# A change to a kernel

A Trainium2 kernel in raw Bass. Each change is traced through the code before it is run; then its result is given, and at the end why.

## The inputs

From the reference program:

~~~python
D_MODEL = 1024
BATCH = 1
SEQ = 256
DEPTH = 2
CTX_LEN = 256
GRID_W = 64
MIX_WIDTH = D_MODEL
A_WIDTH = MIX_WIDTH // 2
A_GROUPS = 4
A_GROUP_CH = A_WIDTH // A_GROUPS
A_CHUNK = 128
NA_HEADS = 8
NA_HEAD_DIM = (MIX_WIDTH - A_WIDTH) // NA_HEADS
NA_WIDTH = NA_HEADS * NA_HEAD_DIM
NA_WIN_ROWS = 8
NA_WIN_COLS = 16
O_NA_Q = 2 * A_WIDTH
O_NA_K = O_NA_Q + NA_WIDTH
O_NA_V = O_NA_K + NA_WIDTH
AB_IN_WIDTH = O_NA_V + NA_WIDTH
FN_WIDTH = MIX_WIDTH // 2
FN_GROUPS = 4
FN_GROUP_CH = FN_WIDTH // FN_GROUPS
GLA_HEADS = 4
GLA_VAL_WIDTH = MIX_WIDTH - FN_WIDTH
GLA_KEY_WIDTH = GLA_VAL_WIDTH // 2
GLA_DK = GLA_KEY_WIDTH // GLA_HEADS
GLA_DV = GLA_VAL_WIDTH // GLA_HEADS
GLA_LOW_RANK = 16
GLA_GATE_TEMP = 16.0
GLA_CHUNK = 64
O_Q = FN_WIDTH
O_K = O_Q + GLA_KEY_WIDTH
O_V = O_K + GLA_KEY_WIDTH
O_G = O_V + GLA_VAL_WIDTH
O_A = O_G + GLA_VAL_WIDTH
CD_IN_WIDTH = O_A + 2 * GLA_LOW_RANK
FFN_HIDDEN = -(-8 * D_MODEL // (3 * 256)) * 256
ROPE_BASE = 10000.0
RMS_EPS = 1e-6
def setup_inputs(seed=0):
    out = dict(first_inputs(seed))
    for name, value in second_inputs(seed + 1).items():
        if name != "x":
            out[name + "_2"] = value
    return out
def setup_inputs(seed=0):
    import zlib
    import numpy as np
    out = dict(_drawn_inputs(seed))
    spreads = {}
    factors = {'ab_sgu_norm_w': 4.17,
     'ab_sgu_b': 4.471,
     'ab_rel_bias': 4.228,
     'cd_decay_b_fwd': 5.575,
     'cd_decay_b_bwd': 6.329,
     'cd_head_norm_w': 4.107,
     'ev_ckv_gain_2': 6.802,
     'ev_sinks_2': 52.553,
     'od_pe_k_2': 37.632,
     'od_pe_v_2': 4.453}
    for name, (base, spread) in spreads.items():
        noise = np.random.default_rng([zlib.crc32(name.encode()), seed]).standard_normal(out[name].shape)
        drawn = base * np.exp(spread * noise) if base else spread * noise
        out[name] = jnp.asarray(drawn.astype(out[name].dtype))
    for name, factor in factors.items():
        out[name] = (out[name] * factor).astype(out[name].dtype)
    return out
~~~

## The kernel

This version passes the check below. Parts that the changes do not touch are left out, as marked.

~~~python
from contextlib import ExitStack
import math
import numpy as np
import concourse.bass as bass
from concourse import mybir
F32 = mybir.dt.float32
U32 = mybir.dt.uint32
F32R = mybir.dt.float32r
ALU = mybir.AluOpType
ACT = mybir.ActivationFunctionType
AX_X = mybir.AxisListType.X
P = 128
D = 1024
DC = D // P
SEQ = 256
CTX = 256
TT = SEQ + CTX
# ... lines 18 to 25 left out
TILES = 16
SLOT = TILES * P
RING = 6
# ... lines 29 to 50 left out
SLOTS_ADA = 16 * DC // TILES
ADA_FIRST = [(0, n) for n in range(16, 40)]
# ... lines 53 to 59 left out
AB_AT = SLOTS_ADA
# ... lines 61 to 71 left out
    def up(self, name, n=1):
        self.count[name] = self.count.get(name, 0) + n
        v = self.count[name]
        return v + self.i * self.per[name] if self.i is not None and name in self.per else v
    def enter(self, i, per):
        self.i, self.per, self.before = i, per, dict(self.count)
# ... lines 78 to 83 left out
def build(nc, stream, ada_stream, c_rows, small, x_t, ctx_t, mem_t, ab_bias, sgu, t5_bias, band_bias, cmp_bias, out):
    with ExitStack() as ctx:
        def sb(name, cols, dt=F32):
            return ctx.enter_context(nc.sbuf_tensor(name, [P, cols], dt))
        sems = {}
        def sem(name):
            if name not in sems:
                sems[name] = ctx.enter_context(nc.semaphore(name))
            return sems[name]
        with ExitStack() as plain:
            ring, hs, arena = (plain.enter_context(nc.sbuf_tensor(name, [P, cols], F32)) for name, cols in (
                ("ring", RING * SLOT),
                ("h_normed", DC * TT),
                ("arena", ARENA)))
        ring_part, hs_part = sb("ring_part", RING * SLOT, F32R), sb("h_part", DC * TT, F32R)
        arena_part = sb("arena_part", ARENA, F32R)
# ... lines 100 to 108 left out
        PS = [ctx.enter_context(nc.psum_tensor(f"bank{i}", [P, 512], F32)) for i in range(BANKS)]
        xv = xs[:, :].rearrange("p (c t) -> p c t", c=DC)
        hv = hs[:, :].rearrange("p (c t) -> p c t", c=DC)
# ... lines 112 to 118 left out
        ident, ones = small_at("ident"), small_at("ones")
        def area(at, cols, pattern=None, **dims):
            assert at + cols <= ARENA, (at, cols)
            v = arena[:, at:at + cols]
            return v.rearrange(pattern, **dims) if pattern else v
        def part_area(at, cols, pattern=None, **dims):
            v = arena_part[:, at:at + cols]
            return v.rearrange(pattern, **dims) if pattern else v
# ... lines 127 to 139 left out
        sqv = area(0, DC * TT, "p (c t) -> p c t", c=DC)
        ada_row = area(4096, 2048)
        CHUNK = 1024
        rows_first, rows_late = (area(at, 2048, "p (s k) -> p s k", s=2) for at in (20320, 17920))
        junk_first, junk_late = area(10240, CHUNK), area(19968, CHUNK)
        chunks_first = [area(22368 + CHUNK * i, CHUNK) for i in range(FIRST_RING)]
        chunks_late = [area(20992 + CHUNK * i, CHUNK) for i in range(LATE_RING)]
        uT = area(0, 2048, "p (g t) -> p g t", g=4)
        v_tok = area(2048, 2048, "p (t c) -> p t c", t=4)
# ... lines 149 to 164 stand in the diff
        act_low = part_area(4096, 2048, "p (f t) -> p f t", f=FB)
        act_high = part_area(6144, 2048, "p (f t) -> p f t", f=FB)
        down_acc = area(8192, 4096, "p (c t) -> p c t", c=DC)
        silu_buf = [area(12288 + 512 * i, 512) for i in range(2)]
        slot_high = [part_area(13312 + SLOT * i, SLOT) for i in range(2)]
# ... lines 170 to 261 left out
        def full(b):
            return sem(f"bank_full{b}")
        def free(b):
            return sem(f"bank_free{b}")
        class Book(Tally):
# ... lines 267 to 279 left out
            def next_bank(self):
                b = self.round % BANKS
                self.round += 1
                return self.fill(b)
# ... lines 284 to 302 left out
            def filled(self):
                return self._nth(self.turn - 1) + 1
# ... lines 305 to 326 left out
        class Weights:
            def __init__(self, book):
                self.book, self.t, self.i, self.per = book, 0, None, 0
            def landed(self):
# ... lines 331 to 334 left out
                self.book.eng.wait_ge(sem(f"slot_landed{n % RING}"), v)
# ... lines 336 to 356 left out
        def products(book, w, n_out, rhs, cols, kc=DC, ready=None):
            pair = []
            if ready:
# ... lines 360 to 363 left out
                both, _ = w.tiles(TILES)
# ... lines 365 to 395 left out
        def sum_pe(book, name, at, cols, chunks=DC):
# ... lines 397 to 403 left out
        def root_act(book, cols, eps_at, n=D, to=None):
            b = book.next_bank()
            book.eng.wait_ge(full(b), book.filled())
# ... lines 407 to 415 left out
        def squares_act(book, cols, ready, sq=None):
            sq = sqv if sq is None else sq
            for c in range(DC):
                ready(c)
                nc.scalar.activation(sq[:, c, 0:cols], xv[:, c, 0:cols], ACT.Square).then_inc(sem("squared"), 1)
# ... lines 421 to 429 left out
        def rms_dve(book, l, m, sides, rooted=False):
            if not rooted:
                root_dve(book, SEQ * sides)
            for c in range(DC):
                for s in range(sides):
                    t = slice(SEQ * s, SEQ * (s + 1))
                    nc.vector.scalar_tensor_tensor(hv[:, c, t], xv[:, c, t], scalev[:, l, m, c, s:s + 1],
                                                   rstd[:, t], ALU.mult, ALU.mult).then_inc(sem("scaled"), 1)
        def residual_dve(book, l, m, sides, between=None):
            for c in range(DC):
                b = book.next_bank()
                book.eng.wait_ge(full(b), book.filled())
                for s in range(sides):
                    t = slice(SEQ * s, SEQ * (s + 1))
                    last = nc.vector.scalar_tensor_tensor(xv[:, c, t], PS[b][:, t], gain(l, m, c, s), xv[:, c, t],
# ... lines 445 to 449 left out
        def ln_pe(book, ready):
            b = book.next_bank()
            book.eng.wait_ge(free(b), book.emptied())
            for c in range(DC):
                ready(c)
                m = nc.tensor.matmul(PS[b][:, X2], ones, xv[:, c, X2], start=c == 0, stop=c == DC - 1)
            m.then_inc(full(b), 1)
            sum_pe(book, "squared", lambda c: sqv[:, c, X2], SEQ)
        def ln_act(book, n):
            b = book.next_bank()
            book.eng.wait_ge(full(b), book.filled())
            nc.scalar.activation(mean[:, :], PS[b][:, X2], ACT.Identity, scale=1.0 / D).then_inc(free(b), 1)
            for c in range(DC):
                book.eng.wait_ge(sem("centred"), book.up("centred"))
                nc.scalar.activation(sqv[:, c, X2], xv[:, c, X2], ACT.Square).then_inc(sem("squared"), 1)
# ... lines 465 to 469 left out
        def ln_residual_dve(book, between=None):
            for c in range(DC):
                b = book.next_bank()
                book.eng.wait_ge(full(b), book.filled())
# ... lines 474 to 480 left out
        def low_dve(low, value, high):
            return nc.vector.tensor_tensor(low, value, high.bitcast(F32), ALU.subtract)
        def split_slot(book, n, i, used=None, per=RING):
            if used is not None:
                book.eng.wait_ge(sem("slots_used"), used if i is None else used + i * per)
            landed = 16 * (n // RING + 1)
            book.eng.wait_ge(sem(f"slot_landed{n % RING}"), landed if i is None else landed + i * (16 * per // RING))
            at, high = slice(n % RING * SLOT, (n % RING + 1) * SLOT), slot_high[n % 2]
            round_dve(book, high, ring[:, at])
            low_dve(ring_part[:, at], ring[:, at], high).then_inc(sem("slot_split"), 1)
        def slot_high_act(book, n, highs, fresh=False):
# ... lines 492 to 503 stand in the diff
            shift_high_act(book, l, m, sides, in_high)
        def shift_high_act(book, l, m, sides, high):
            for c in range(DC):
                for s in range(sides):
                    t = slice(SEQ * s, SEQ * (s + 1))
                    book.eng.wait_ge(sem("scaled"), book.up("scaled"))
                    nc.scalar.activation(high[:, c, t], hv[:, c, t], ACT.Identity, bias=shift(l, m, c, s))\
                        .then_inc(sem("in_high"), 1)
        def rms_split_dve(book, l, m, sides, high=None, rooted=False):
# ... lines 513 to 515 left out
            for c in range(DC + 1):
                for s in range(sides):
                    t = slice(SEQ * s, SEQ * (s + 1))
                    if c < DC:
                        nc.vector.scalar_tensor_tensor(hv[:, c, t], xv[:, c, t], scalev[:, l, m, c, s:s + 1],
                                                       rstd[:, t], ALU.mult, ALU.mult).then_inc(sem("scaled"), 1)
                for s in range(sides):
                    t = slice(SEQ * s, SEQ * (s + 1))
                    if c:
                        book.eng.wait_ge(sem("in_high"), book.up("in_high"))
                        ins = nc.vector.scalar_tensor_tensor(h_part[:, c - 1, t], hv[:, c - 1, t],
                                                             shift(l, m, c - 1, s),
                                                             high[:, c - 1, t].bitcast(F32), ALU.add, ALU.subtract)
                if c:
                    ins.then_inc(sem("in_split"), 1)
        def ln_act_split(book, n):
            b = book.next_bank()
            book.eng.wait_ge(full(b), book.filled())
            nc.scalar.activation(mean[:, :], PS[b][:, X2], ACT.Identity, scale=1.0 / D).then_inc(free(b), 1)
            for c in range(DC):
                book.eng.wait_ge(sem("centred"), book.up("centred"))
                nc.scalar.activation(sqv[:, c, X2], xv[:, c, X2], ACT.Square).then_inc(sem("squared"), 1)
# ... lines 538 to 561 left out
                                                   in_high[:, c - 1, X2].bitcast(F32), ALU.add, ALU.subtract)                        .then_inc(sem("in_split"), 1)
        def split_product(book, w, out_ap, high, low, start, stop, tile=None, highs=None):
            first = w.t % TILES == 0 if tile is None else tile == 0
            if first:
# ... lines 566 to 572 stand in the diff
                m.then_inc(sem("slots_used"), 1)
            nc.tensor.matmul(out_ap, w_high, low, start=False, stop=False)
            return nc.tensor.matmul(out_ap, w_low, high, start=False, stop=stop)
        def split_products(book, w, n_out, high, low, cols, highs, ready="in_split"):
# ... lines 577 to 580 left out
            for k in range(DC):
                book.eng.wait_ge(sem(ready), book.up(ready))
                for n, b in enumerate(pair):
                    m = split_product(book, w, PS[b][:, 0:cols], high[:, k, 0:cols], low[:, k, 0:cols],
                                      k == 0, k == DC - 1, tile=n * DC + k, highs=highs)
# ... lines 586 to 588 left out
            more_split_products(book, w, n_out - 2, high, low, cols, highs)
        def more_split_products(book, w, n_out, high, low, cols, highs):
            for n in range(n_out):
                b = book.next_bank()
                book.eng.wait_ge(free(b), book.emptied())
                for k in range(DC):
                    m = split_product(book, w, PS[b][:, 0:cols], high[:, k, 0:cols], low[:, k, 0:cols],
                                      k == 0, k == DC - 1, highs=highs)
                m.then_inc(full(b), 1)
        def split_token_products(book, w, high, low, tiles, highs, n=2):
            banks = []
            for t in range(tiles):
                banks.append(book.next_bank())
                book.eng.wait_ge(free(banks[-1]), book.emptied())
            per = DC // n
            for k in range(DC):
# ... lines 605 to 611 stand in the diff
                    m = nc.tensor.matmul(PS[b][:, :], x_high, w_high, start=k == 0, stop=False)
                    if j == 0 and t == 0:
                        m.then_inc(sem("slots_used"), 1)
                    nc.tensor.matmul(PS[b][:, :], x_high, w_low, start=False, stop=False)
                    m = nc.tensor.matmul(PS[b][:, :], x_low, w_high, start=False, stop=k == DC - 1)
# ... lines 617 to 620 left out
        def ffn_block_pe(book, w, low, cols, nf, first_use=False):
            pair = []
            if first_use:
                for _ in range(2):
                    pair.append(book.next_bank())
                    book.eng.wait_ge(free(pair[-1]), book.emptied())
                for k in range(DC):
                    book.eng.wait_ge(sem("in_split"), book.up("in_split"))
                    for n, b in enumerate(pair):
# ... lines 630 to 650 left out
        def ffn_block_act(book, cols, nf):
            for f in range(nf):
# ... lines 653 to 655 left out
                book.eng.wait_ge(full(b), book.filled())
# ... lines 657 to 659 left out
        def ffn_block_dve(book, cols, nf, n, i, ahead, between=None):
            todo = list(range(n + 2, n + ahead))
            for f in range(nf):
# ... lines 663 to 665 left out
                book.eng.wait_ge(full(b), book.filled())
# ... lines 667 to 671 left out
                low_dve(low, act_buf[:, 0:cols], high).then_inc(sem("act_split"), 1)
# ... lines 673 to 676 left out
            for c in range(DC):
                b = book.next_bank()
                book.eng.wait_ge(full(b), book.filled())
# ... lines 680 to 745 left out
        def attention_pe(book, steps):
            turned, outs = {}, []
            for what, a in order(len(steps)):
                units = steps[a]["units"]
                if what == "S":
# ... lines 751 to 753 left out
                    for u, m, (to, q, k) in by_turns([unit["scores"] for unit in units]):
                        ins = nc.tensor.matmul(to, q, k, start=True, stop=True)
                        if m == len(units[u]["scores"]) - 1:
                            ins.then_inc(full(score_bank(units[u]["n"])), 1)
                elif what == "T":
                    book.eng.wait_ge(sem("probs_ready"), book.up("probs_ready"))
                    turned[a] = []
                    for unit in units:
# ... lines 762 to 764 left out
                        for j, e in enumerate(unit["turns"]):
                            ins = nc.tensor.transpose(PS[b][:, j * P:(j + 1) * P], e, ident)
                        ins.then_inc(full(b), 1)
                elif steps[a]["outs"]:
# ... lines 769 to 774 left out
                    for u, m, (to, v, p, first, last) in by_turns(values if steps[a]["halves"] else [sum(values, [])]):
                        ins = nc.tensor.matmul(to, v, p, start=first, stop=last)
                    ins.then_inc(full(b), 1)
            return outs[-2:]
        def attention_act(book, steps):
            for what, a in order(len(steps)):
                st = steps[a]
                units = st["units"]
                if what == "S":
                    book.eng.wait_ge(sem("scores_ready"), book.up("scores_ready"))
                    segs, per = st["segs"], st["n"] // len(units)
                    for u, unit in enumerate(units):
                        b = book.fill(score_bank(unit["n"]))
                        for n in range(u * per, u * per + per):
# ... lines 789 to 791 left out
                            ins = nc.scalar.activation(segs[:, n, :], src, ACT.Exp,
# ... lines 793 to 795 left out
                        if unit["direct"] is not None:
                            ins.then_inc(free(b), 1)
                    if st["joint"]:
                        ins = nc.scalar.activation(segs, segs, ACT.Exp)
                    if units[-1]["direct"] is None:
                        ins.then_inc(sem("exp_ready"), 1)
                elif what == "T":
                    for u, unit in enumerate(units):
# ... lines 804 to 806 left out
                        book.eng.wait_ge(full(b), book.filled())
                        cols = P * len(unit["turns"])
                        dst = pt_buf[unit["n"] % 4] if st["keep"] is None else st["keep"][u]
                        nc.scalar.activation(dst[:, 0:cols], PS[b][:, 0:cols], ACT.Copy).then_inc(free(b), 1)
                elif st["outs"]:
                    b = book.fill(out_bank(a))
                    book.eng.wait_ge(full(b), book.filled())
                    for dst, src in st["outs"]:
                        ins = nc.scalar.activation(dst, src, ACT.Copy)
                    ins.then_inc(free(b), 1)
        def attention_dve(book, steps):
# ... lines 818 to 842 left out
            for what, a in order(len(steps)):
                st = steps[a]
                units, segs, n = st["units"], st["segs"], st["n"]
                if what == "S":
# ... lines 847 to 852 left out
                    for u, unit in enumerate(units):
                        b = book.fill(score_bank(unit["n"]))
                        taken.append(book.turn - 1)
                        book.eng.wait_ge(full(b), book.filled())
# ... lines 857 to 859 left out
                        if unit["direct"] is not None:
                            ins = nc.vector.tensor_reduce(least[:, u * per:u * per + per], unit["direct"], AX_X, ALU.max,
                                                          negate=True)
                            continue
                        for dst, src, bias in unit["fills"]:
                            if bias is None:
                                ins = nc.vector.tensor_scalar(dst, src, st["scale"], None, ALU.mult)
                            else:
                                ins = nc.vector.scalar_tensor_tensor(dst, src, st["scale"], bias, ALU.mult, ALU.add)
                        ins.then_inc(free(b), 1)
                    if st["direct"]:
                        st["exp_turns"] = taken
                        ins.then_inc(sem("dve_step"), 1)
# ... lines 873 to 875 left out
                    else:
# ... lines 877 to 881 left out
                        ins = nc.vector.tensor_reduce(least, st["maxed"], AX_X, ALU.max, negate=True)
                        if st["joint"]:
                            ins.then_inc(sem("dve_step"), 1)
                            step_done()
                            w = segs.shape[2]
                            ins = nc.vector.tensor_tensor(
                                segs, segs, least.rearrange("p (n o) -> p n o", o=1).broadcast_to([P, n, w]), ALU.add)
                        ins.then_inc(sem("scores_ready"), 1)
# ... lines 890 to 893 left out
                elif what == "T":
                    for unit in units:
                        b = book.fill(turned_bank(unit["n"]))
                        turned[unit["n"]] = book.turn - 1
                        if st["copy_dve"]:
                            book.eng.wait_ge(full(b), book.filled())
# ... lines 900 to 1009 left out
        def nsa_steps():
# ... lines 1011 to 1026 left out
            for t, heads in ((1, 1), (0, 2)):
                for i0 in range(0, 8, heads):
# ... lines 1029 to 1054 left out
                    steps.append(step(a, units, 4 * heads, nk, 64 ** -0.5,
                                      [(hv[:, i0:i0 + heads, t * P:(t + 1) * P], bank_at(o, heads, P))], gate=gate))
# ... lines 1057 to 1059 left out
        def _(pe):
            bk = Book(pe)
            w = Weights(bk)
            h_all = lambda k: hv[:, k, :]
            h_x = lambda k: hv[:, k, 0:SEQ]
# ... lines 1065 to 1078 left out
            sums, b = bk.next_bank(), bk.next_bank()
            def ada_products(k):
                rows, first = w.tiles(TILES)
                for j in range(4):
                    m = nc.tensor.matmul(PS[b][32 * j:32 * j + 2, :], silu_c[:, 2 * k:2 * k + 2],
                                         rows[:, j * 512:(j + 1) * 512], start=k == 0, stop=k == DC - 1)
                    if first and j == 0:
# ... lines 1086 to 1102 stand in the diff
                    nc.tensor.matmul(columns, rows, ident[0:2, 0:2], start=True, stop=True)
                else:
                    m = nc.tensor.transpose(columns, rows, ident[0:2, 0:2])
            m.then_inc(full(b), 1)
            split_products(bk, w, 4, ab_high, h_part, TT, ab_slot_high)
            split_token_products(bk, w, ab_high, h_part, 4, ab_slot_high)
            more_split_products(bk, w, 8, ab_high, h_part, TT, ab_slot_high)
            split_token_products(bk, w, ab_high, h_part, 4, ab_slot_high)
            pe.wait_ge(sem("ab_landed"), 48)
# ... lines 1112 to 1122 left out
            split_products(bk, w, DC, mixed_high, h_part, TT, out_slot_high, ready="mixed_split")
            sum_pe(bk, "squared", lambda c: sq_out[:, c, :], TT)
            ffn_pe(bk, w, h_part, TT)
            sum_pe(bk, "squared", lambda c: sqv[:, c, :], TT)
# ... lines 1127 to 1131 left out
            token_products(bk, w, lambda k, t: hv[:, k, t * P:(t + 1) * P], 4)
# ... lines 1133 to 1135 left out
            for k in range(DC):
                m = nc.tensor.matmul(PS[b][0:32, :], low[:, k, :], hv[:, k, :], start=k == 0, stop=k == DC - 1)
# ... lines 1138 to 1266 left out
            nc.tensor.matmul(PS[b][:, X2], ones, c_sq, start=True, stop=True).then_inc(full(b), 1)
# ... lines 1268 to 1377 left out
            nc.tensor.matmul(PS[b][:, 16:24], ones, e_one[:, 1, :], start=False, stop=True).then_inc(full(b), 1)
# ... lines 1379 to 1407 left out
            with nc.tensor.Fori(0, times) as i:
                bk.enter(i, MOE_BANKS, {"picked": 2, "moe_split": SLOTS_EXPERT})
                at_slot = 0
                def project(b):
# ... lines 1412 to 1414 left out
                    for k in range(DC):
                        if k % 4 == 0:
                            pe.wait_ge(sem("moe_split"), bk.up("moe_split"))
                            where, w_high = moe_slot(at_slot)
# ... lines 1419 to 1437 left out
                def down(f_blk, ready):
                    nonlocal at_slot
                    pe.wait_ge(*bk.freed(ready))
                    for n in range(2):
# ... lines 1442 to 1446 left out
                        where, w_high = moe_slot(at_slot)
                        at_slot += 1
                        for f in range(FB):
                            at = f * 512
                            high, low = w_high[:, at:at + 512], ring_part[:, where.start + at:where.start + at + 512]
# ... lines 1452 to 1489 left out
        def _(act):
            bk = Book(act)
            def to(dst, func=ACT.Copy, rows=slice(0, P), cols=TT, scale=1.0):
                b = bk.next_bank()
                act.wait_ge(full(b), bk.filled())
                nc.scalar.activation(dst, PS[b][rows, 0:cols], func, scale=scale).then_inc(free(b), 1)
            act.wait_ge(sem("small_landed"), 16)
            nc.scalar.activation(silu_c[:, :], small_at("c2"), ACT.Silu).then_inc(sem("silu_c_ready"), 1)
            act.wait_ge(sem("x_landed"), 32)
            squares_act(bk, TT, lambda c: None)
# ... lines 1500 to 1506 stand in the diff
            def silu_rows(rows, times):
# ... lines 1508 to 1516 stand in the diff
                if g == 1:
                    slot_high_act(bk, AB_AT + 2, ab_slot_high)
            slot_high_act(bk, AB_AT + 3, ab_slot_high)
            slot_high_act(bk, AB_AT + 4, ab_slot_high)
# ... lines 1521 to 1523 left out
            slot_high_act(bk, AB_AT + 5, ab_slot_high)
# ... lines 1525 to 1530 left out
            for c in range(4):
                to(qT[:, c, :])
                if c == 1:
# ... lines 1534 to 1549 stand in the diff
            last = lambda c: act.wait_ge(*bk.freed(bk.turn - DC + c))
            added = lambda c: act.wait_ge(sem("ffn_added"), bk.up("ffn_added"))
            act.wait_ge(sem("mod_ready"), 2)
            rms_split_act(bk, 0, 1, 2, last, sq_out)
# ... lines 1554 to 1565 left out
            def mem_out(layer):
                for c in range(4):
                    to(mem_keys[layer][:, c, :], cols=SEQ)
                for t in range(2):
                    b = bk.next_bank()
                    act.wait_ge(full(b), bk.filled())
                    nc.scalar.activation(mem_values[layer][:, t, :, :], PS[b][:, :].rearrange("p (j e) -> p j e", j=2),
                                         ACT.Copy).then_inc(free(b), 1)
# ... lines 1574 to 1601 left out
            for g in range(4):
                to(hv[:, g, X2], cols=SEQ)
# ... lines 1604 to 1670 left out
            for t in range(2):
                for hc in range(2):
                    b = bk.next_bank()
                    act.wait_ge(full(b), bk.filled())
                    nc.scalar.activation(x_tok_high[:, t, hc * 512:(hc + 1) * 512], PS[b][:, :], ACT.Copy)\
                        .then_inc(sem("x_tok_high"), 1)
            def split_high(n, i=None):
                v = (FIRST + n) // RING + 1
                act.wait_ge(sem(f"slot_landed{(FIRST + n) % RING}"),
                            16 * v if i is None else 16 * v + i * (16 * SLOTS_EXPERT // RING))
                where, high = moe_slot(n)
                nc.scalar.activation(high, ring[:, where], ACT.Copy).then_inc(sem("moe_high"), 1)
            def gathered():
                for n in range(4):
                    b = bk.fill(7 - n % 2)
                    act.wait_ge(full(b), bk.filled())
# ... lines 1687 to 1689 left out
            def gates_turned():
                b = bk.fill(1)
                act.wait_ge(full(b), bk.filled())
                nc.scalar.activation(pick_gT, PS[b][:, 0:SEQ], ACT.Copy).then_inc(free(b), 1)
# ... lines 1694 to 1703 left out
            with nc.scalar.Fori(0, times) as i:
                bk.enter(i, MOE_BANKS, {})
                def gate_silu(f_blk):
                    g = bk.fill(f_blk % 2)
                    act.wait_ge(full(g), bk.filled())
# ... lines 1709 to 1711 left out
                def hidden_high(f_blk):
                    b = bk.fill(6 + f_blk % 2)
                    act.wait_ge(full(b), bk.filled())
                    nc.scalar.activation(e_high[f_blk % 2].rearrange("p f s -> p (f s)"), PS[b][:, :], ACT.Copy)\
                        .then_inc(sem("hid_high"), 1)
                def down_done(n):
                    b = bk.fill(4 + n)
                    act.wait_ge(full(b), bk.filled())
                    nc.scalar.activation(e_acc[:, n * 512:(n + 1) * 512], PS[b][:, :], ACT.Copy).then_inc(free(b), 1)
                for n in range(HIGH_AHEAD, SLOTS_EXPERT + HIGH_AHEAD):
# ... lines 1722 to 1730 left out
                    elif n - HIGH_AHEAD > DOWN_5_END:
# ... lines 1732 to 1738 left out
        def _(dve):
            bk = Book(dve)
            def to(dst, rows=slice(0, P), cols=TT):
                b = bk.next_bank()
                dve.wait_ge(full(b), bk.filled())
# ... lines 1744 to 1756 left out
            def ada_chunk(chunk, rows, junk, l, n, sides):
                if sides == 2:
                    if bk.count.get("junk_written"):
                        dve.wait_ge(sem("junk_written"), bk.count["junk_written"])
                    bk.up("junk_written")
                    nc.vector.scalar_tensor_tensor(junk, chunk, 1.0, rows[:, 1, :], ALU.mult, ALU.mult,
                                                   accum_out=modv[:, l, n, 1:2]).then_inc(sem("junk_written"), 1)
                nc.vector.scalar_tensor_tensor(chunk, chunk, 1.0, rows[:, 0, :], ALU.mult, ALU.mult,
                                               accum_out=modv[:, l, n, 0:1]).then_inc(sem("chunk_used"), 1)
            def first_chunks(begin, end):
                for k in range(begin, end):
                    l, n = ADA_FIRST[k]
                    dve.wait_ge(sem(f"chunk_landed{k % FIRST_RING}"), 16 * (k // FIRST_RING + 1))
                    ada_chunk(chunks_first[k % FIRST_RING], rows_first, junk_first, l, n, 2)
            def late_chunk(k):
                l, n = (ADA_OUT + ADA_LOOP + ADA_REST)[k]
# ... lines 1773 to 1779 stand in the diff
            dve.wait_ge(*bk.freed(bk.turn - 1))
            mod_scaled(0, 0)
            dve.wait_ge(sem("x_landed"), 32)
            slot_low_dve(bk, AB_AT, ab_slot_high)
            rms_split_dve(bk, 0, 0, 2, ab_high, rooted=True)
            slot_low_dve(bk, AB_AT + 1, ab_slot_high)
            bk.turn += 4 + 4
            dve.wait_ge(sem("c_rows_ready"), 1)
            for n in range(2, 7):
                first_chunks(3 * n - 6, 3 * n - 3)
                slot_low_dve(bk, AB_AT + n, ab_slot_high)
# ... lines 1791 to 1797 left out
            slot_low_dve(bk, AB_AT + 7, ab_slot_high)
# ... lines 1799 to 1802 left out
            slot_low_dve(bk, AB_AT + 8, ab_slot_high)
            first_chunks(21, 24)
            dve.wait_ge(sem("chunk_used"), len(ADA_FIRST))
            with_bias(modv[:, 0, 16:40, :], ada_bv[:, 0, 16:40, :])
            mod_scaled(0, 1)
# ... lines 1808 to 1813 stand in the diff
            for g in range(4):
                b = bk.next_bank()
                dve.wait_ge(full(b), bk.filled())
                in4 = PS[b][:, :].rearrange("p (t q) -> p t q", t=4)
                nc.vector.scalar_tensor_tensor(
                    gate_tmp.rearrange("p (t q) -> p t q", t=4), in4, small_at("sgu_norm_w")[:, g:g + 1],
                    sgu_b[:, g:g + 1, :].broadcast_to([P, 4, P]), ALU.mult, ALU.add).then_inc(free(b), 1)
# ... lines 1821 to 1839 stand in the diff
            def ffn_residual(l, sides):
                for c in range(DC):
                    for s in range(sides):
                        t = slice(SEQ * s, SEQ * (s + 1))
                        ins = nc.vector.scalar_tensor_tensor(xv[:, c, t], down_acc[:, c, t], gain(l, 1, c, s),
                                                             xv[:, c, t], ALU.mult, ALU.add)
                    ins.then_inc(sem("ffn_added"), 1)
                dve.wait_ge(sem("ffn_added"), bk.up("ffn_added", DC))
            mod_flat = mod[:, :].rearrange("p (n s) -> p n s", s=2)
            def loop_chunks(f, i):
                for j in ((0, 1), (2, 3, 4), (5, 6), (7, 8))[f]:
# ... lines 1851 to 1853 left out
                    if j < LOOP_TWO:
                        at = bass.ds(i * LOOP_TWO + 40 + j, 1)
                        dve.wait_ge(sem("junk_written"), i * LOOP_TWO + bk.count["junk_written"] + j)
                        nc.vector.scalar_tensor_tensor(junk_late, chunk, 1.0, rows_late[:, 1, :], ALU.mult, ALU.mult,
                                                       accum_out=mod_flat[:, at, 1]).then_inc(sem("junk_written"), 1)
# ... lines 1859 to 1862 left out
            def rest_chunks(f, i):
                if f == 0:
                    bk.up("junk_written", 5 * LOOP_TWO)
# ... lines 1866 to 1883 left out
            for d in range(2):
                for c in range(2):
                    b = bk.next_bank()
                    dve.wait_ge(full(b), bk.filled())
# ... lines 1888 to 1892 left out
            for c in range(4):
                b = bk.next_bank()
                dve.wait_ge(full(b), bk.filled())
# ... lines 1896 to 1927 left out
            for d in range(2):
                for c in range(2):
                    run = running[:, d, c, :]
                    for part in range(2):
                        turns = [bk.turn, bk.turn + 1]
                        banks = []
                        for _ in range(2):
                            banks.append(bk.next_bank())
                            dve.wait_ge(full(banks[-1]), bk.filled())
                        steps = [0, 1, 2, 3] if d == 0 else [3, 2, 1, 0]
                        n_steps = 4 - part
                        for k, n in enumerate(steps[:n_steps]):
                            kv = PS[banks[n % 2]][:, (n // 2) * P:(n // 2 + 1) * P]
                            dec = decay[:, d, c, n + 4 * (1 - part):n + 4 * (1 - part) + 1]
                            if part == 0 and k == 0:
                                ins = nc.vector.tensor_copy(run, kv)
                            else:
                                old = states[:, d, c, n, :] if part else run
                                new = states[:, d, c, steps[k + 1] if part else steps[0], :]
                                ins = nc.vector.scalar_tensor_tensor(new if part or k == 3 else run, old, dec, kv,
                                                                     ALU.mult, ALU.add)
                            if k >= n_steps - 2:
                                ins.then_inc(free(banks[n % 2]), 1)
                                dve.wait_ge(*bk.freed(turns[n % 2]))
                            else:
                                ins.then_inc(sem("dve_step"), 1)
                                dve.wait_ge(sem("dve_step"), bk.up("dve_step"))
            tri = small_at("tri", "p (d l) -> p d l", d=2)
            for d in range(2):
                for h in range(4):
                    b = bk.next_bank()
                    dve.wait_ge(full(b), bk.filled())
# ... lines 1960 to 1963 left out
            for h in range(4):
                dve.wait_ge(*bk.freed(bk.turn - 4))
                b = bk.next_bank()
                dve.wait_ge(full(b), bk.filled())
# ... lines 1968 to 1992 left out
            dve.wait_ge(full(b), bk.filled())
# ... lines 1994 to 1999 left out
            for t in range(2):
                for h in range(8):
# ... lines 2002 to 2005 left out
                    if h == 0:
                        ins = nc.vector.tensor_scalar(s, rb, wi, None, ALU.mult)
                    else:
                        ins = nc.vector.scalar_tensor_tensor(s, rb, wi, s, ALU.mult, ALU.add)
                    ins.then_inc(sem("score_added"), 1)
# ... lines 2011 to 2073 left out
            dve.wait_ge(full(b), bk.filled())
            nc.vector.tensor_copy(kcmpT[:, 0:15], PS[b][:, 0:15]).then_inc(free(b), 1)
            b = bk.next_bank()
            dve.wait_ge(full(b), bk.filled())
            for j in range(4):
                rows = slice(32 * j, 32 * j + 15)
                ins = nc.vector.tensor_copy(v_cmp[rows, j, :, :].rearrange("p g e -> p (g e)"), PS[b][rows, 0:P])
            ins.then_inc(free(b), 1)
# ... lines 2082 to 2109 left out
            dve.wait_ge(full(b), bk.filled())
# ... lines 2111 to 2149 left out
            def choose(n_th):
                for t in range(2):
                    for n, table in enumerate((e_pos, e_in, e_gate)):
                        ins = nc.vector.tensor_copy(cur[:, t, n:n + 1], table[:, t, n_th])
                ins.then_inc(sem("routed"), 1)
                dve.wait_ge(sem("routed"), bk.up("routed"))
                for t in range(2):
                    ins = nc.vector.tensor_scalar(pick[:, t, :], small_at("slot_id"), cur[:, t, 0:1], cur[:, t, 1:2],
                                                  ALU.is_equal, ALU.mult)
                ins.then_inc(sem("picked"), 1)
                dve.wait_ge(sem("picked"), bk.up("picked"))
                for t in range(2):
                    ins = nc.vector.tensor_scalar(pick_g[:, t, :], pick[:, t, :].bitcast(F32), cur[:, t, 2:3], None, ALU.mult)
                ins.then_inc(sem("picked"), 1)
                dve.wait_ge(sem("picked"), bk.up("picked"))
            def split_low(n):
                dve.wait_ge(sem("moe_high"), bk.up("moe_high"))
                where, high = moe_slot(n)
                low_dve(ring_part[:, where], ring[:, where], high).then_inc(sem("moe_split"), 1)
# ... lines 2169 to 2175 left out
            with nc.vector.Fori(0, times) as i:
                bk.enter(i, MOE_BANKS, {"routed": 1, "picked": 2, "moe_high": SLOTS_EXPERT, "hid_high": MB})
                def gated(f_blk):
# ... lines 2179 to 2181 left out
                    dve.wait_ge(full(u), bk.filled())
# ... lines 2183 to 2206 left out
                for cc in range(4):
                    b = bk.fill(1 + 2 * (cc % 2))
                    dve.wait_ge(full(b), bk.filled())
# ... lines 2210 to 2220 left out
        def _(pool):
# ... lines 2222 to 2224 left out
            for k in range(len(ADA_FIRST)):
# ... lines 2226 to 2229 left out
                if k == 12:
                    pool.dma_start(consts[:, N_EARLY:], small[:, N_EARLY:]).then_inc(sem("ab_landed"), 16)
            pool.wait_ge(sem("chunk_used"), len(ADA_FIRST))
            pool.dma_start(area(AB_BIAS + 4096, 1024), sgu).then_inc(sem("ab_landed"), 16)
            pool.dma_start(area(AB_BIAS, 4096), ab_bias).then_inc(sem("ab_landed"), 16)
            pool.wait_ge(sem("late_room"), 1)
            pool.dma_start(area(17920, 2048), c_rows).then_inc(sem("c_rows_landed"), 16)
            for k in range(len(ADA_CHUNKS) - len(ADA_FIRST)):
# ... lines 2238 to 2240 left out
                if k >= LATE_RING:
                    pool.wait_ge(sem("chunk_used"), len(ADA_FIRST) + k - LATE_RING + 1)
# ... lines 2243 to 2257 left out
        def _(sp):
            def load(n, i=None, per=0, at=None):
# ... lines 2260 to 2265 left out
                sp.dma_start(ring[:, n % RING * SLOT:(n % RING + 1) * SLOT], stream[at, :, :])\
                    .then_inc(sem(f"slot_landed{n % RING}"), 16)
# ... lines 2268 to 2300 left out
        f, before = slice(512 * b, 512 * b + 512), slice(512 * b - 512, 512 * b)
# ... lines 2302 to 2387 left out
    for name, (at, w) in COL.items():
# ... lines 2389 to 2429 left out
    flat, at = stream.transpose(0, 2, 1, 3), 0
# ... lines 2431 to 2468 left out
~~~

## The check

Each version is built for the chip and then run in the instruction-level simulator with its race detector on. The run must end, and the outputs must be finite and agree with the reference within bounds. A version can fail by a data race, a semaphore race, a deadlock, NaN or inf, wrong values, a read of memory that it has not written, or a refusal by the build. The simulator fills memory that was never written with NaN and refuses most reads of bytes that still belong to an earlier tile. The race detector takes semaphore waits and drains, with what follows from them, as order. Queue order serves between TensorE's matmuls and transposes, except in the row-tile case below; on another engine it does not order a compute instruction's write after an earlier compute instruction's read, whatever the distance. It also counts as data races, when nothing orders them, two engines on one PSUM bank and 32-partition quadrant, reads included; two matmuls from different row tiles of one tiling mode into one bank and quadrant; and two Pool instructions in which different Q7 cores both read or both write the same 16 partitions, the cores being counted from each operand's start partition. A wait on an engine's compute instruction covers its earlier compute instructions. Most reads of SBUF or PSUM bytes last written under another tensor's name are refused, padding included.

## Change 1, to the kernel above

~~~diff
--- before.py
+++ after.py
@@ -149,16 +149,16 @@
         qT = area(4096, 2048, "p (c t) -> p c t", c=4)
         kT = area(6144, 2048, "p (c t) -> p c t", c=4)
         v_att = area(8192, 2048, "p (t c) -> p t c", t=4)
-        gate_tmp = area(10240, 512)
+        gate_tmp = area(18784, 512)
         v_junk = rstd[:, :]
         AB_BIAS = ARENA - 5120
         ab_biasv = area(AB_BIAS, 4096, "p (h q k) -> p h q k", h=8, q=2)
         sgu_w = area(AB_BIAS + 4096, 512, "p (g q) -> p g q", g=4)
         sgu_b = area(AB_BIAS + 4608, 512, "p (g q) -> p g q", g=4)
         ab_high = part_area(11264, 4096, "p (c t) -> p c t", c=DC)
-        mixed_high = part_area(4096, 4096, "p (c t) -> p c t", c=DC)
-        ab_slot_high = [part_area(15360 + SLOT * i, SLOT) for i in range(2)]
-        out_slot_high = [part_area(SLOT * i, SLOT) for i in range(2)]
+        mixed_high = part_area(2048, 4096, "p (c t) -> p c t", c=DC)
+        ab_slot_high = {AB_AT + n: part_area(15360 + SLOT * (n % 2), SLOT) for n in range(10)}
+        out_slot_high = {AB_AT + 10 + n: part_area(at, SLOT) for n, at in enumerate((10240, 6144, 0, 6144))}
         sq_out = area(8192, DC * TT, "p (c t) -> p c t", c=DC)
         in_high = part_area(0, 4096, "p (c t) -> p c t", c=DC)
         act_buf = area(17408, 512)
@@ -492,12 +492,12 @@
             if not fresh:
                 book.eng.wait_ge(sem("slots_used"), n)
             book.eng.wait_ge(sem(f"slot_landed{n % RING}"), 16 * (n // RING + 1))
-            nc.scalar.activation(highs[n % 2], ring[:, n % RING * SLOT:(n % RING + 1) * SLOT], ACT.Copy)\
+            nc.scalar.activation(highs[n], ring[:, n % RING * SLOT:(n % RING + 1) * SLOT], ACT.Copy)\
                 .then_inc(sem("slot_rounded"), 1)
         def slot_low_dve(book, n, highs):
             at = slice(n % RING * SLOT, (n % RING + 1) * SLOT)
             book.eng.wait_ge(sem("slot_rounded"), book.up("slot_rounded"))
-            low_dve(ring_part[:, at], ring[:, at], highs[n % 2]).then_inc(sem("slot_split"), 1)
+            low_dve(ring_part[:, at], ring[:, at], highs[n]).then_inc(sem("slot_split"), 1)
         def rms_split_act(book, l, m, sides, ready, sq=None):
             squares_act(book, SEQ * sides, ready, sq)
             root_act(book, SEQ * sides, 0)
@@ -566,7 +566,7 @@
                 book.eng.wait_ge(sem("slot_split"), book.up("slot_split"))
             n, at = w.t // TILES, (w.t % TILES if tile is None else tile) * P
             w.t += tile is None
-            w_high = (highs or slot_high)[n % 2][:, at:at + P]
+            w_high = (highs[n] if highs else slot_high[n % 2])[:, at:at + P]
             w_low = ring_part[:, n % RING * SLOT + at:n % RING * SLOT + at + P]
             m = nc.tensor.matmul(out_ap, w_high, high, start=start, stop=False)
             if first:
@@ -605,7 +605,7 @@
                 r, j = w.t // TILES, k % per
                 if j == 0:
                     book.eng.wait_ge(sem("slot_split"), book.up("slot_split"))
-                w_high = highs[r % 2][:, j * 512:(j + 1) * 512]
+                w_high = highs[r][:, j * 512:(j + 1) * 512]
                 w_low = ring_part[:, r % RING * SLOT + j * 512:r % RING * SLOT + (j + 1) * 512]
                 for t, b in enumerate(banks):
                     x_high, x_low = (x[:, k, t * P:(t + 1) * P] for x in (high, low))
@@ -1086,17 +1086,20 @@
                         m.then_inc(sem("slots_used"), 1)
                 if k == DC - 1:
                     m.then_inc(full(b), 1)
-            for k in range(5):
+            squares_after = [1, 1, 2, 2, 2, 0, 0, 0]
+            c = 0
+            for k in range(DC):
                 ada_products(k)
-            for c in range(DC):
-                pe.wait_ge(sem("squared"), bk.up("squared"))
-                m = nc.tensor.matmul(PS[sums][:, :], ones, sqv[:, c, :], start=c == 0, stop=c == DC - 1)
-            m.then_inc(full(sums), 1)
-            for k in range(5, DC):
-                ada_products(k)
+                for _ in range(squares_after[k]):
+                    pe.wait_ge(sem("squared"), bk.up("squared"))
+                    m = nc.tensor.matmul(PS[sums][:, :], ones, sqv[:, c, :], start=c == 0, stop=c == DC - 1)
+                    c += 1
+                if c == DC and squares_after[k]:
+                    m.then_inc(full(sums), 1)
             rows_out = bk.freed(bk.turn - 1)
             b = bk.next_bank()
             pe.wait_ge(*rows_out)
+            pe.wait_ge(sem("rows_copied"), 1)
             for n in range(TILES):
                 columns, rows = PS[b][:, 2 * n:2 * n + 2], ada_row[0:2, n * P:(n + 1) * P]
                 if n == 0:
@@ -1500,7 +1503,7 @@
             root_act(bk, TT, 0)
             b = bk.next_bank()
             act.wait_ge(full(b), bk.filled())
-            for j in range(4):
+            for j in range(2):
                 m = nc.scalar.activation(ada_row[0:2, j * 512:(j + 1) * 512], PS[b][32 * j:32 * j + 2, :], ACT.Copy)
             m.then_inc(free(b), 1)
             bk.turn += 1
@@ -1508,9 +1511,9 @@
                 act.wait_ge(sem("c_rows_landed"), 16 * times)
                 nc.scalar.activation(rows, rows, ACT.Silu).then_inc(sem("c_rows_ready"), 1)
             slot_high_act(bk, AB_AT, ab_slot_high, fresh=True)
+            slot_high_act(bk, AB_AT + 1, ab_slot_high, fresh=True)
             act.wait_ge(sem("mod_ready"), 1)
             shift_high_act(bk, 0, 0, 2, ab_high)
-            slot_high_act(bk, AB_AT + 1, ab_slot_high, fresh=True)
             silu_rows(rows_first, 1)
             for g in range(4):
                 to(uT[:, g, :], ACT.Gelu_apprx_tanh)
@@ -1534,16 +1537,22 @@
                     slot_high_act(bk, AB_AT + 6, ab_slot_high)
             for n in range(7, 10):
                 slot_high_act(bk, AB_AT + n, ab_slot_high)
-            bk.turn += 4 + 4 + 4
-            act.wait_ge(sem("ab_landed"), 48)
-            act.wait_ge(sem("sgu_ready"), 4)
+            act.wait_ge(sem("junk_written"), len(ADA_FIRST))
             slot_high_act(bk, AB_AT + 10, out_slot_high, fresh=True)
-            slot_high_act(bk, AB_AT + 11, out_slot_high, fresh=True)
+            def mixed_high_act(c):
+                nc.scalar.activation(mixed_high[:, c, :], hv[:, c, :], ACT.Copy).then_inc(sem("mixed_high"), 1)
+            bk.turn += 4 + 4 + 3
+            b = bk.next_bank()
+            act.wait_ge(full(b), bk.filled())
+            for c in range(4):
+                act.wait_ge(sem("sgu_ready"), c + 1)
+                mixed_high_act(c)
             attention_act(bk, ab_steps())
             act.wait_ge(*bk.freed(bk.turn - 1))
-            for c in range(DC):
-                nc.scalar.activation(mixed_high[:, c, :], hv[:, c, :], ACT.Copy).then_inc(sem("mixed_high"), 1)
-            slot_high_act(bk, AB_AT + 12, out_slot_high)
+            for c in range(4, DC):
+                mixed_high_act(c)
+            slot_high_act(bk, AB_AT + 11, out_slot_high, fresh=True)
+            slot_high_act(bk, AB_AT + 12, out_slot_high, fresh=True)
             silu_rows(rows_late, 2)
             slot_high_act(bk, AB_AT + 13, out_slot_high)
             bk.turn += DC
@@ -1773,7 +1782,11 @@
                 dve.wait_ge(sem(f"late_landed{k % LATE_RING}"), 16 * (k // LATE_RING + 1))
                 ada_chunk(chunks_late[k % LATE_RING], rows_late, junk_late, l, n, 2 if n < 16 else 1)
             root_dve(bk, TT)
-            bk.turn += 1
+            b = bk.next_bank()
+            dve.wait_ge(full(b), bk.filled())
+            for j in range(2, 4):
+                ins = nc.vector.tensor_copy(ada_row[0:2, j * 512:(j + 1) * 512], PS[b][32 * j:32 * j + 2, :])
+            ins.then_inc(sem("rows_copied"), 1)
             b = bk.next_bank()
             dve.wait_ge(full(b), bk.filled())
             nc.vector.tensor_tensor(mod[:, 0:32], PS[b][:, 0:32], ada_b[:, 0:32], ALU.add).then_inc(free(b), 1)
@@ -1808,6 +1821,7 @@
             for c in range(2, 4):
                 to(kT[:, c, :])
             slot_low_dve(bk, AB_AT + 9, ab_slot_high)
+            slot_low_dve(bk, AB_AT + 10, out_slot_high)
             for t in range(4):
                 to(v_att[:, t, :])
             dve.wait_ge(sem("ab_landed"), 48)
@@ -1821,19 +1835,19 @@
                 dve.wait_ge(*bk.freed(bk.turn - 1))
                 nc.vector.tensor_tensor(hv[:, g, :], gate_tmp, uT[:, g, :], ALU.mult).then_inc(sem("sgu_ready"), 1)
                 dve.wait_ge(sem("sgu_ready"), bk.up("sgu_ready"))
-            slot_low_dve(bk, AB_AT + 10, out_slot_high)
-            slot_low_dve(bk, AB_AT + 11, out_slot_high)
             attention_dve(bk, ab_steps())
+            nc.vector.memset(junk_late[:, 0:1], 0.0).then_inc(sem("late_room"), 1)
             for c in range(DC):
                 dve.wait_ge(sem("mixed_high"), bk.up("mixed_high"))
                 low_dve(h_part[:, c, :], hv[:, c, :], mixed_high[:, c, :]).then_inc(sem("mixed_split"), 1)
-            nc.vector.memset(junk_late[:, 0:1], 0.0).then_inc(sem("late_room"), 1)
+            slot_low_dve(bk, AB_AT + 11, out_slot_high)
+            slot_low_dve(bk, AB_AT + 12, out_slot_high)
             def out_chunks(c):
                 if c == 0:
                     dve.wait_ge(sem("c_rows_ready"), 2)
-                elif c in (1, 3):
-                    slot_low_dve(bk, AB_AT + 12 + c // 2, out_slot_high)
-                for k in ((0, 1), (2,), (3, 4), (), (5,), (6,), (7,), ())[c]:
+                elif c == 3:
+                    slot_low_dve(bk, AB_AT + 13, out_slot_high)
+                for k in ((0, 1), (2,), (3,), (), (4,), (5,), (6,), (7,))[c]:
                     late_chunk(k)
             residual_dve(bk, 0, 0, 2, between=ffn_begin_dve(bk, 0, TT, out_chunks, clear=False, at=(4, 5)))
             rms_split_dve(bk, 0, 1, 2)
~~~

### Trace

1. The hunks, in order.
 - Views: `gate_tmp` 10240 → 18784. `mixed_high` 4096 → 2048. `ab_slot_high` becomes a dict over slots AB_AT+0..9 at 15360/17408. `out_slot_high` becomes a dict: +10 at 10240, +11 at 6144, +12 at 0, +13 at 6144.
 - `slot_high_act`, `slot_low_dve`, `split_product`, `split_token_products`: index by slot number instead of by parity.
 - PE ada loop: the sums of squares are interleaved with `ada_products`; a wait on `rows_copied` is added.
 - ACT: copies ada rows 0..1 only; rounds AB_AT+1 before the shift.
 - ACT: a `junk_written` wait, then slot +10 before the SGU; `mixed_high` is made in two halves; slots +11 and +12 follow attention.
 - DVE: copies ada rows 2..3, increments `rows_copied`.
 - DVE: `slot_low_dve` of +10 goes before `v_att`.
 - DVE: `late_room` moves earlier, +11 and +12 follow the mixed split, and late chunks are redistributed.

2. Slot numbers. `AB_AT = SLOTS_ADA = 16*8//16 = 8`, so the dict keys are 8..17 and 18..21. `split_products(..., 4)` uses 4·8/16 = 2 slots (8, 9). The first token products use `per = 4`, so 2 slots (10, 11). `more_split_products(..., 8)` uses 12..15. The second token products use 16 and 17. `out_slot_high` then serves 18..21, which is 8·8/16 = 4 slots. Every lookup finds a key.

3. Ada interleave. `squares_after` gives 1+1+2+2+2 = 8. At k = 4, `c == DC and squares_after[k]` holds, and `m` is then the c = 7 sum, so `full(sums)` is raised once. At k = 5..7 the entry is 0. The open groups of the sums and of the ada products lie in banks `sums` and `b`, which are different, so a start flag in one leaves the other's bits alone.

4. Can ACT and DVE collide on the ada bank? ACT reads partitions 0 and 32 upward (j = 0, 1), and DVE reads 64 and 96 upward (j = 2, 3). The Trainium skill's PSUM page says different quadrants of one bank may be accessed together. Both wait for `full(b)`. PE waits for ACT's `free` through `rows_out` and for `rows_copied` at 1 before reading `ada_row`, so all four row pieces are written first.

5. AB_AT+1 rounded earlier. It writes 17408..19456 with `fresh=True`, the first use of that half. DVE takes `slot_rounded` in order, 8 then 9, and its `rms_split_dve` sits between; ACT raises both without needing DVE. The later `mod_ready` wait depends on DVE's earlier work only. No cycle shows.

6. `gate_tmp` at 18784..19296 lies inside the odd `ab_slot_high` (17408..19456), last used for slot 17. DVE first runs `to(v_att[:, t, :])` for four tiles, each behind `full(b)`. The last of those banks fills only with PE's last slot 17 matmul, which itself followed `slot_split` of DVE's own low pass. PE's reads and DVE's earlier read are therefore both ordered before the new write. The later `c_rows` DMA into 17920..19968 waits for `late_room`, raised by a memset after the attention and so after the last `gate_tmp` read.

7. The new slot 18 buffer is 10240..12288, as SLOT is 16·128 = 2048. It covers `junk_first` (10240..11264) and the first 1024 columns of `ab_high` (11264..15360). With 512 columns per chunk, those are chunks c = 0 (11264..11776) and c = 1 (11776..12288). Question: has PE finished reading those chunks when ACT writes there?

8. ACT's sequence is `for n in range(7, 10): slot_high_act(bk, AB_AT + n, ab_slot_high)`, then `act.wait_ge(sem("junk_written"), len(ADA_FIRST))`, then `slot_high_act(bk, AB_AT + 10, out_slot_high, fresh=True)`. The last rounding before it, slot 17, waits `slots_used >= 17`. Each slot k raises the semaphore on its first matmul, making k+1: slot 0 gives 1, slot 8 gives 9, slot 16 gives 17. So 17 means that the first matmul of slot 16 (k = 0, t = 0) is done, and slots up to 15 entirely.

9. What remains for PE in slot 16: `for t, b in enumerate(banks)` at k = 0 still has the other tiles, and k = 1 has four tiles, each with two matmuls on `x_high`. All of these read `ab_high[:, 0]` or `ab_high[:, 1]`, hence 11264..12288. Count 18, the first matmul of slot 17 (k = 4), would show them finished. `fresh=True` drops the `slots_used` wait for slot 18.

10. Do the other waits supply that order? `junk_written >= 24` comes from DVE's `first_chunks(21, 24)`, which follows `slot_low_dve(bk, AB_AT + 8, ...)`, the pass PE needs before even starting slot 16. The printed DVE lines up to there wait for nothing in slot 16's products. `slot_landed0 >= 64` says that slot 18 has replaced slot 12 in ring slot 0. That reuse needs slot 12 finished, a count of 14. SP's wait line is left out, but nothing in the reuse calls for 18.

11. What the removed lines held: before this change ACT waited `sgu_ready >= 4` ahead of slot 18, which followed all `v_att` products. The new order keeps only the junk hazard closed. The overlap is also likely in time, since a single 2048-column copy for slot 17 stands against the many matmuls left in k = 0 and 1. ACT's write over PE's pending reads is unordered. If it lands early, the v products also read weight values.

12. The remaining places. `mixed_high` c = 0..3 (2048..4096, over `v_tok`) waits for the fourth SGU bank, so PE's reads of `v_tok` are over, and for `sgu_ready` c+1. The chunks c = 4..7 (4096..6144, over `qT`) follow attention. Slot 19 over `kT` and slot 20 over `uT` follow attention and `sgu_ready` 4. Slot 21 reuses 6144 behind `slots_used >= 21`, which means slot 19 is done. DVE's slot 18 low pass before `v_att` needs only ACT's rounding, so it closes no cycle.

13. Weighing: the one fault is ACT's write of slot 18 at 11264..12288 against PE's reads of `ab_high` chunks 0 and 1 for slot 16. It rests on the printed waits and is missing order on every schedule. Wrong values could follow, but the race detector would meet it first. The forecast is a data race.

Verdict before the run: it fails with a data race (chance of passing: 8 in 100).

### Result

The version failed with a data race.

~~~text
RaceCondition: Single-core race (core 0)
WRITE(arena_part) without proper synchronization with prior op READ(arena_part) which is PE instruction #442, but this WRITE is only synchronized with PE instructions through #441.
Prior Instruction I-550 :  PE Matmult out=[dt.float32@bank3_set:[[512, 128], [1, 512]]] in=[dt.float32r@ring_part_set+8192:[[12288, 128], [1, 512]], dt.float32r@arena_part_set+11264:[[25440, 128], [1, 128]]] start_tensor_calc=False stop_tensor_calc=False tile_size=(128, 128) tile_position=(0, 0) 
Current Instruction I-7274 : ACT Activation wait:S[slot_landed0]>=64 out=[dt.float32r@arena_part_set+10240:[[25440, 128], [1, 2048]]] in=[dt.float32@ring_set:[[12288, 128], [1, 2048]], 0, 1, 0] func=ActivationFunctionType.Copy  update:S[slot_rounded]++1
~~~

## Trying a fix

Steps 8 to 10 found this fault: I-7274 is slot 18's rounding at 10240, and PE #442, I-550, is slot 16's second matmul, reading `ab_high` at 11264. ACT's order stops at #441. The repair must supply `slots_used >= 18`, which `fresh=True` suppresses.

~~~diff
--- before.py
+++ after.py
@@ -1539,5 +1539,5 @@
                 slot_high_act(bk, AB_AT + n, ab_slot_high)
             act.wait_ge(sem("junk_written"), len(ADA_FIRST))
-            slot_high_act(bk, AB_AT + 10, out_slot_high, fresh=True)
+            slot_high_act(bk, AB_AT + 10, out_slot_high)
             def mixed_high_act(c):
                 nc.scalar.activation(mixed_high[:, c, :], hv[:, c, :], ACT.Copy).then_inc(sem("mixed_high"), 1)
~~~

Count 18 comes from slot 17's first matmul, after every slot 16 read of chunks 0 and 1. That matmul needs DVE's low pass of slot 17, which precedes DVE's wait for slot 18, so no deadlock cycle shows. The remaining risk is a hidden fault: attention buffers in left-out lines may overlap slot 18, or the earlier `late_room` may release bytes that PE or ACT still reads. A pass is more likely than not. Chance of passing: 76 in 100.

The patched version passed the check.

The run confirms that waiting for `slots_used` at 18 orders slot 18's rounding behind the reads of chunks 0 and 1; the patched version was not run on a chip. This cures the fault. The try's "must" is too strict: any other wait that follows those reads would order the write as well. It gives up the overlap of that rounding with slot 16's products. The forecast's worries about attention buffers and `late_room` rested on left-out lines, and the run reported neither. No hunk was tested alone.

## Why change 1 failed

The deciding rule: a `slots_used` count raised by a slot's first matmul proves that matmul and the earlier slots finished, not the rest of its own slot. A later wait on another semaphore helps only if it follows those remaining reads, and ACT's waits on `junk_written` and `slot_landed0` did not. Before the change, slot 18's high part lay at 0..2048, off `ab_high`, behind `sgu_ready` at 4. On a chip, the Trainium skill's architecture overview calls unsynchronised access by independent engines a real hazard: an early write would feed weights into the v products.

The trace in hindsight. The forecast before the run was right, by the real cause. Steps 7 to 9 decided it: the overlap 11264..12288, count 17 standing for slot 16's first matmul, and 18 as the count that would suffice, which is what the patched version waits for.

Step 9's list, "still has the other tiles", passes over the first tile's own second `x_high` matmul, which is the read the message names.

Step 10 leaves SP's wait unseen, and the message settles that it gave no order past that first matmul. Step 6 rests on a left-out `full` increment, and step 11's timing is a guess. The pass of the patched version bears out, in the simulator, that the moves of `gate_tmp`, `mixed_high` and the ada copies are ordered there.

To carry over. When a weight buffer is moved onto a live operand's bytes, recheck its `fresh=True` and find a wait that covers the last read of the overlapped bytes; a count raised by a slot's first matmul does not cover that slot's later reads.
